# A change to a kernel

A Trainium2 kernel in raw Bass. Each change is traced through the code before it is run; then its result is given, and at the end why.

## The inputs

From the reference program:

~~~python
D_MODEL = 1024
BATCH = 1
SEQ = 1024
DEPTH = 2
PLE_DIM = 256
N_HEADS_DIFF = 4
DIFF_HEAD_DIM = 128
DIFF_HALF = DIFF_HEAD_DIM // 2
N_HEADS_FOX = 4
FOX_HEAD_DIM = 128
DIFF_W = N_HEADS_DIFF * DIFF_HEAD_DIM
FOX_W = N_HEADS_FOX * FOX_HEAD_DIM
MIX_W_EVEN = DIFF_W + FOX_W
EVEN_IN = 3 * DIFF_W + 3 * FOX_W + N_HEADS_FOX
Q_BLOCK = 128
GLA_HEADS = 4
GLA_DK = (D_MODEL // 2) // GLA_HEADS
GLA_DV = D_MODEL // GLA_HEADS
GLA_LOWRANK = 16
GLA_GATE_NORM = 16.0
GLA_CHUNK = 64
MIX_W_ODD = GLA_HEADS * GLA_DV
ODD_IN = 2 * GLA_HEADS * GLA_DK + 2 * GLA_HEADS * GLA_DV + GLA_LOWRANK
D_FF = 4 * D_MODEL
EPS = 1e-6
N_EVEN = (DEPTH + 1) // 2
N_ODD = DEPTH // 2
kernel_name = "hybrid_diff_fox_gla_trunk"
_drawn_inputs = setup_inputs
def setup_inputs(seed: int = 0) -> dict:
    key = jax.random.key(seed)
    ks = jax.random.split(key, 32)
    def nrm(k, shape, scale):
        return jax.random.normal(k, shape, jnp.float32) * scale
    def gain(k, shape):
        return 1.0 + 0.02 * jax.random.normal(k, shape, jnp.float32)
    return {
        "x": nrm(ks[0], (BATCH, SEQ, D_MODEL), 1.0),
        "p": nrm(ks[1], (DEPTH, BATCH, SEQ, PLE_DIM), 1.0),
        "norm_mix": gain(ks[2], (DEPTH, D_MODEL)),
        "norm_mlp": gain(ks[3], (DEPTH, D_MODEL)),
        "norm_ple": gain(ks[4], (DEPTH, D_MODEL)),
        "norm_final": gain(ks[5], (D_MODEL,)),
        "even_w_in": nrm(ks[6], (N_EVEN, D_MODEL, EVEN_IN), D_MODEL ** -0.5),
        "even_b_f": jax.random.uniform(ks[7], (N_EVEN, N_HEADS_FOX), jnp.float32, 1.0, 4.0),
        "lam_q1": nrm(ks[8], (N_EVEN, DIFF_HALF), 0.1),
        "lam_k1": nrm(ks[9], (N_EVEN, DIFF_HALF), 0.1),
        "lam_q2": nrm(ks[10], (N_EVEN, DIFF_HALF), 0.1),
        "lam_k2": nrm(ks[11], (N_EVEN, DIFF_HALF), 0.1),
        "diff_subln": gain(ks[12], (N_EVEN, DIFF_HEAD_DIM)),
        "even_w_o": nrm(ks[13], (N_EVEN, MIX_W_EVEN, D_MODEL), MIX_W_EVEN ** -0.5),
        "odd_w_in": nrm(ks[14], (N_ODD, D_MODEL, ODD_IN), D_MODEL ** -0.5),
        "odd_w_gk": nrm(ks[15], (N_ODD, GLA_LOWRANK, GLA_HEADS * GLA_DK), GLA_LOWRANK ** -0.5),
        "odd_b_gk": nrm(ks[16], (N_ODD, GLA_HEADS * GLA_DK), 0.1),
        "gla_onorm": gain(ks[17], (N_ODD, GLA_DV)),
        "odd_w_o": nrm(ks[18], (N_ODD, MIX_W_ODD, D_MODEL), MIX_W_ODD ** -0.5),
        "w_up": nrm(ks[19], (DEPTH, D_MODEL, D_FF), D_MODEL ** -0.5),
        "w_down": nrm(ks[20], (DEPTH, D_FF, D_MODEL), D_FF ** -0.5),
        "w_ple_gate": nrm(ks[21], (DEPTH, D_MODEL, D_MODEL), D_MODEL ** -0.5),
        "w_ple_proj": nrm(ks[22], (DEPTH, PLE_DIM, D_MODEL), PLE_DIM ** -0.5),
    }
def setup_inputs(seed=0):
    import zlib
    import numpy as np
    out = dict(_drawn_inputs(seed))
    spreads = {}
    factors = {'norm_ple': 49.634,
     'norm_final': 7.282,
     'lam_k1': 8.0,
     'lam_q2': 8.0,
     'diff_subln': 5.114,
     'odd_b_gk': 3.101,
     'gla_onorm': 30.901,
     'norm_mlp': 2.786}
    for name, (base, spread) in spreads.items():
        noise = np.random.default_rng([zlib.crc32(name.encode()), seed]).standard_normal(out[name].shape)
        drawn = base * np.exp(spread * noise) if base else spread * noise
        out[name] = __import__('jax').numpy.asarray(drawn.astype(out[name].dtype))
    for name, factor in factors.items():
        out[name] = (out[name] * factor).astype(out[name].dtype)
    return out
~~~

## The kernel

This version passes the check below. Parts that the changes do not touch are left out, as marked.

~~~python
from contextlib import ExitStack
import concourse.bass as bass
from concourse import mybir
from concourse.alu_op_type import AluOpType as ALU
F32 = mybir.dt.float32
F32R = mybir.dt.float32r
I32 = mybir.dt.int32
ACT = mybir.ActivationFunctionType
AX = mybir.AxisListType.X
ds = bass.ds
P = 128
D = 1024
SEQ = 1024
KT = D // P
HALF = SEQ // 2
NQT = SEQ // P
# ... lines 17 to 26 left out
HEADS = 8
DIFF_HEADS = 4
FIRST_PRODUCTS = 26
GLA_HEADS = 4
DK = 128
DV = 256
LOWRANK = 16
LEVELS = 7
EPS = 1e-6
# ... lines 36 to 42 stand in the diff
O_ORDER = [0, 1, 2, 4, 5, 6, 3, 7]
PANELS_MIX = 1 + 3 * HEADS
# ... lines 45 to 47 left out
GROUPS_LATE = [(0, HALF), (HALF, HALF // 2), (HALF + HALF // 2, HALF // 2)]
# ... lines 49 to 91 left out
    def at(self, add=0):
        v = self.c + add
        for k, r in self.terms:
            v = r * k + v
        return v
    def cols(self, n, scale=None, add=0):
        s = self.times(n if scale is None else scale)
        return ds(s.at(add), n)
class Chain:
    def __init__(self, eng, sem):
        self.eng, self.sem, self.base, self.n = eng, sem, Idx(0), 0
    def link(self, ins):
        self.n += 1
        ins.then_inc(self.sem, 1)
        self.eng.wait_ge(self.sem, self.base.at(self.n))
    def enter(self, reg, steps, start=0):
# ... lines 108 to 126 left out
PLAN = [plan_layer(0), plan_layer(1)]
# ... lines 128 to 141 left out
RAMP = {(15, 2): [(0, 0)], (15, 3): [(0, 1), (0, 2)], (15, 4): [(0, 3), (1, 0)], (15, 5): [(0, 4), (0, 5), (1, 1)],
# ... lines 143 to 146 left out
def taken_in(n, j):
    found = list(RAMP.get((n, j), []))
# ... lines 149 to 186 left out
def build_trunk(nc, x_t, p_t, panels, folds, gains, b_f, lam_vec, g_sub, w_gk, b_gk, g_on, out_t):
# ... lines 188 to 191 left out
    ctx = ExitStack()
    with ctx:
# ... lines 194 to 202 left out
        def sb(name, shape, dt=F32):
            return ctx.enter_context(nc.sbuf_tensor(name, shape, dt))
        def sem(name):
            return ctx.enter_context(nc.semaphore(name))
# ... lines 207 to 231 left out
        v_t, c_row, q_raw, k_raw, lmask_built = m["v_t"], m["c_row"], m["q_raw"], m["k_raw"], m["lmask_built"]
        p_hi = [b_lo[:, KT - 1].rearrange("p (k n) -> p k n", k=2), a_hi[:, 4].rearrange("p (k n) -> p k n", k=2)]
        o_raw1, dec, lev, att = m["o_raw1"], m["dec"], m["lev"], m["att"]
        q_dec, k_dec, k_tok, gl_t, resets = m["q_dec"], m["k_dec"], m["k_tok"], m["gl_t"], m["resets"]
        m = overlay(
            [("h", [P, KT, SEQ], F32)],
            [("q_hi", [P, SEQ], F32R), ("q_lo", [P, SEQ], F32R), ("k_hi", [P, SEQ], F32R),
             ("k_lo", [P, SEQ], F32R), ("v_hi", [P, NQT, P], F32R), ("v_lo", [P, NQT, P], F32R),
             ("prob", [P, 2, SEQ], F32)],
            [("q_t", [P, SEQ], F32), ("k_t", [P, SEQ], F32), ("vg_t", [P, 2, SEQ], F32),
# ... lines 242 to 247 stand in the diff
        whi = sb("whi", [P, 2, KT, P], F32R)
        wlo = sb("wlo", [P, 2, KT, P], F32R)
        rstd = sb("rstd", [P, SEQ])
        m = overlay([("sumsq", [P, 2, HALF], F32)],
                    [("q2_rest", [P, SEQ], F32R)])
        sumsq, q2_rest = m["sumsq"], m["q2_rest"]
        m = overlay([("zt", [P, 2, HALF], F32), ("zs", [P, 2, HALF], F32)],
                    [("cm", [P, SEQ], F32R), ("q1_rest", [P, SEQ], F32R)])
# ... lines 256 to 273 stand in the diff
        GSUB, BF, BGK, GON = 10, 11, 12, 16
        LAM1, LAM2 = 18, 19
        NEG, L, RL = 20, 24, 28
        C2 = 32
        SEL = 36
# ... lines 279 to 281 left out
        gemm_ps = ctx.enter_context(nc.psum_tensor("gemm_ps", [P, 2, HALF], F32))
        s_ps = ctx.enter_context(nc.psum_tensor("s_ps", [P, 2, SEQ], F32))
# ... lines 284 to 300 left out
        gains_loaded, const_loaded, const_ready = sem("gains_loaded"), sem("const_loaded"), sem("const_ready")
        gp_const, lam_exp, ph_ready = sem("gp_const"), sem("lam_exp"), sem("ph_ready")
# ... lines 303 to 306 left out
        scores_ready, negmax_ready, exp_ready, w_ready = (sem("scores_ready"), sem("negmax_ready"),
# ... lines 308 to 311 left out
        pv_ready, o_evacuated = sem("pv_ready"), sem("o_evacuated")
        sub_sq, sub_sum, sub_ms, sub_root, sub_done = (sem("sub_sq"), sem("sub_sum"), sem("sub_ms"),
# ... lines 314 to 319 stand in the diff
        raw_scaled = sem("raw_scaled")
        sig_ready, h_ready, o_gated = sem("sig_ready"), sem("h_ready"), sem("o_gated")
# ... lines 322 to 424 left out
            return {"T1": (b11, b12, b11), "T3": (b12, b12, b22), "T2": (b11, b22, b11), "T4": (b21, b21, b11)}[name]
# ... lines 426 to 431 stand in the diff
            return a_hi[:, k]
        def late_lo(k):
            return a_hi[:, LATE + k]
        def late_bank(n):
            return s_ps[:, n // 2, n % 2 * HALF:n % 2 * HALF + GROUPS_LATE[n][1]]
        def group_cols(t, n):
            return t.rearrange("p h n -> p (h n)")[:, GROUPS_LATE[n][0]:sum(GROUPS_LATE[n])]
        def half_cols(half):
            return slice(half * HALF, (half + 1) * HALF)
# ... lines 441 to 443 left out
        def _(sp):
# ... lines 445 to 456 left out
            for layer, st in enumerate(PLAN):
# ... lines 458 to 465 left out
                def wo_and_residual(o, first):
                    if first and layer == 1:
                        sp.wait_ge(gla_o, GLA_HEADS * NQT)
# ... lines 469 to 472 left out
                    if first and layer == 0:
                        sp.wait_ge(scores_ready, task(Idx(HEADS - 1), NQT - 1, 0, False).at(1))
# ... lines 475 to 484 left out
                if layer == 0:
                    sp.wait_ge(o_evacuated, 4 * HEADS + 1)
# ... lines 487 to 603 left out
        def _(pe):
            def product(out, hi_w, lo_w, hi_x, lo_x, start, stop):
                nc.tensor.matmul(out, hi_w, hi_x, start=start, stop=False, skip_group_check=True)
                nc.tensor.matmul(out, hi_w, lo_x, start=False, stop=False, skip_group_check=True)
                return nc.tensor.matmul(out, lo_w, hi_x, start=False, stop=stop, skip_group_check=True)
# ... lines 609 to 636 left out
            def filler(share, first):
                done = [0]
                def fill(point):
# ... lines 640 to 654 left out
            def attention(hd, diff, share):
                maps = 2 if diff else 1
                if share is NO_SHARE:
                    def fill(point):
# ... lines 659 to 661 left out
                else:
                    fill = filler(share, hd.times(3) + (PLAN[0]["heads"] + 3))
                def scores(i, mp):
                    keys = (i + 1) * P
                    bank_pair = mp if diff else i % 2
                    qs = slice(i * P, (i + 1) * P)
                    for c0 in range(0, keys, HALF):
                        c1 = min(keys, c0 + HALF)
                        out = s_ps[:, bank_pair, c0:c1]
                        if not diff and c0 and i >= 2 and GROUPS[i - 2] == 2:
                            pe.wait_ge(tr_lo, hd.times(GROUPS_HEAD).at(sum(GROUPS[:i - 1])))
                        if diff:
# ... lines 674 to 687 stand in the diff
                        if g == 1:
                            between()
# ... lines 690 to 695 left out
                        row = prob[:, 1, row_place(i, (i + 1) * P)] if diff else prob[:, i % 2]
# ... lines 697 to 700 left out
                def values(c):
                    groups = sum(GROUPS[:2 * c + 2])
                    pe.wait_ge(tr_lo, hd.times(GROUPS_HEAD).at(groups - GROUPS[2 * c + 1] + 1))
                    pe.wait_ge(o_evacuated, hd.times(4).at(c + 1))
                    for j in range(2 * c + 2):
                        if j == 4:
                            pe.wait_ge(tr_lo, hd.times(GROUPS_HEAD).at(groups))
                        q0 = P if j == 2 * c + 1 else 0
# ... lines 709 to 716 stand in the diff
                        pe.wait_ge(q_second_ready, hd.times(2).at(mp + 1))
                    scores(0, mp)
                first_row(0)
                fill(0)
                pe.wait_ge(unit_free, hd.times(6).at(8))
                pe.wait_ge(o_evacuated, hd.times(4).at(1))
                for t in range(NQT):
                    last = nc.tensor.transpose(to_ps[:, t * P:(t + 1) * P], v_t[:, t * P:(t + 1) * P], ident[:])
# ... lines 725 to 727 left out
                fill(1)
                for i in range(NQT):
                    for mp in range(2):
                        if i + 1 < NQT and mp < maps:
                            if diff:
                                pe.wait_ge(exp_ready, task(hd, i, mp, diff).at(1))
                            elif i >= 1:
# ... lines 735 to 740 stand in the diff
                        values(i // 2 - 1)
                    if not diff and i == 1:
                        pe.wait_ge(sub_sq, hd.at(1 - SUB_LAG))
                        for half in range(2):
# ... lines 745 to 757 stand in the diff
                fill = filler(share, first)
                pe.wait_ge(unit_free, v_panel.times(2).at(2))
                if share.units != 8:
                    pe.wait_ge(on_ms, hd.at())
                for t in range(2):
                    for c in range(NQT):
                        last = nc.tensor.transpose(s_ps[:, t, c * P:(c + 1) * P], vg_t[:, t, c * P:(c + 1) * P], ident[:])
                last.then_inc(vtok_sum, 1)
                fill(0)
# ... lines 767 to 952 left out
            def late_sums(n):
# ... lines 954 to 956 left out
                ins = nc.tensor.matmul(out, ones[:], group_cols(sumsq[:], n), start=True, stop=not last,
                                       skip_group_check=True)
                if last:
                    pe.wait_ge(sq_ready, LATE_SQUARES + LATE_UNITS)
                    ins = nc.tensor.matmul(out, ones[:], zs[:, (LATE_UNITS - 1) % 2, 0:size], start=False, stop=True,
                                           skip_group_check=True)
                ins.then_inc(norm_sum, 1)
            for k in range(LATE_UNITS):
                _, c, size = late_tile(k)
# ... lines 966 to 976 left out
        def _(gp):
            steps = Chain(gp, g_step)
            gp.dma_start(gcol[:], gains).then_inc(gains_loaded, 16)
            gp.dma_start(colc[:, GSUB:GSUB + 1], g_sub).then_inc(const_loaded, 16)
# ... lines 981 to 987 stand in the diff
                                               base=0, pattern=[[-1, P]], channel_multiplier=1))
            steps.link(nc.gpsimd.memset(colc[:, SEL:SEL + DIFF_HEADS], 0.0))
            for row in (0, LOW_ROW):
# ... lines 991 to 998 stand in the diff
                gp.wait_ge(sq_ready, a.at(1))
                return a
            def tile_squares(n, o, first):
                for half in range(2):
                    a = add_squares(n, o, half)
                    if first:
                        if n >= 1:
                            gp.wait_ge(norm_sum, 2 * n)
                        nc.gpsimd.tensor_copy(sumsq[:, half], zs[:, half]).then_inc(sq_added, 1)
# ... lines 1008 to 1153 left out
        def _(act):
# ... lines 1155 to 1157 left out
            def w_hi(p):
# ... lines 1159 to 1163 left out
                A(whi[:, p.parity], wraw[:, p.parity], ACT.Copy).then_inc(w_hi_ready, 1)
            def finish(n, o, half, next_hi):
# ... lines 1166 to 1169 left out
                if next_hi is not None:
                    A(next_hi[:, o.cols(1), half_cols(half)].rearrange("p a n -> p (a n)"), src, ACT.Copy,
                      scale=gcol[:, o.cols(1, add=KT * n)]).then_inc(x_hi_ready, 1)
                A(zs[:, half], src, ACT.Square).then_inc(sq_ready, 1)
            def ln_exp_tables():
                nc.scalar.preload_act_table_set("natural_log_exp_and_others")
            def norm_root_of(n, src=s_ps[:, 0]):
                for half in range(2):
                    act.wait_ge(norm_sum, 2 * n + half + 1)
                    r = rstd[:, half_cols(half)]
                    A(r, src[:, half_cols(half)], ACT.Ln, scale=1.0 / D, bias=eps).then_inc(norm_ms, 1)
                    act.wait_ge(norm_ms, 2 * n + half + 1)
                    A(r, r, ACT.Exp, scale=-0.5).then_inc(norm_root, 1)
# ... lines 1183 to 1193 left out
            def split_q(mp):
                own = map_rows(mp)
                A(q_twice[mp][own], q_raw[own], ACT.Copy).then_inc(qk_hi_ready, 1)
            def second_q(mp):
                own, other = map_rows(mp), map_rows(1 - mp)
                A(q_twice[mp][other], q_raw[own], ACT.Copy).then_inc(q_second_ready, 1)
            def split_qk(hd, diff):
                if not diff:
                    act.wait_ge(unit_free, hd.times(6).at(6))
                    A(q_hi[:], q_raw[:], ACT.Copy).then_inc(qk_hi_ready, 1)
                    A(k_hi[:], k_raw[:], ACT.Copy).then_inc(qk_hi_ready, 1)
# ... lines 1205 to 1209 left out
            def split_gates(hd):
                A(cm[0:GATE_ROWS], c_row[0:GATE_ROWS], ACT.Copy,
                  scale=colc[0:GATE_ROWS, hd.cols(1, add=SEL - DIFF_HEADS)]).then_inc(cm_hi_ready, 1)
            def split_o(src, o, halves=(0, 1)):
                for half in halves:
                    A(a_hi[:, o.cols(1), half_cols(half)].rearrange("p a n -> p (a n)"),
                      src[:, o.cols(1), half_cols(half)].rearrange("p a n -> p (a n)"),
                      ACT.Copy).then_inc(x_hi_ready, 1)
            def attention(hd, diff, share, following, next_diff):
# ... lines 1219 to 1224 left out
                def exps(i, mp):
                    n = (i + 1) * P
# ... lines 1227 to 1233 stand in the diff
                act.wait_ge(vt_ready, hd.at(1))
                A(v_hi[:].rearrange("p a n -> p (a n)"), to_ps[:], ACT.Copy).then_inc(v_hi_ready, 1)
                if not diff:
                    A(v_t[:], o_raw[:, hd.cols(1, scale=1, add=-SUB_LAG)].rearrange("p a n -> p (a n)"),
# ... lines 1238 to 1241 left out
                for i in range(NQT):
# ... lines 1243 to 1245 left out
                    if diff:
                        n, c = (i + 1) * P, RL + 2 * (i % 2)
                        act.wait_ge(coef_ready, hd.times(2 * NQT).at(2 * i + 1))
                        row = prob[:, 0, row_place(i, n)]
                        A(row, row, ACT.Copy, scale=colc[:, c:c + 1]).then_inc(scaled_ready, 1)
# ... lines 1251 to 1263 left out
                    for g in range(GROUPS[i]):
                        n = min(4, i + 1 - 4 * g)
                        act.wait_ge(tr_ready, hd.times(GROUPS_HEAD).at(done + 1))
                        A(pt_hi[:, 4 * g:4 * g + n, (i % 2) * P:(i % 2 + 1) * P],
                          turned(i, g, diff)[:, 0:n * P].rearrange("p (j q) -> p j q", q=P),
                          ACT.Copy).then_inc(tr_hi, 1)
                        done += 1
                        if ahead and g == 0:
# ... lines 1272 to 1277 stand in the diff
                            last = A(v_t[:, half_cols(half)], s_ps[:, half, HALF:SEQ], ACT.Ln, scale=1.0 / P, bias=eps)
                        last.then_inc(sub_ms, 1)
                        act.wait_ge(sub_ms, hd.at(1 - SUB_LAG))
                        A(v_t[:], v_t[:], ACT.Exp, scale=-0.5).then_inc(sub_root, 1)
                    take(4 * i + 5)
                    if ahead:
                        split_k(hd + 1, 1)
                        split_q(1)
# ... lines 1286 to 1293 stand in the diff
                        split_o(o_raw, Idx(O_ORDER[i]))
                take(len(share.counts))
                if last_head:
                    act.wait_ge(o_evacuated, 4 * HEADS + 1)
                    split_o(o_raw, Idx(O_ORDER[KT - 1]))
            def log_sigmoid_part(x, t):
                steps.link(A(t, x, ACT.Abs))
                steps.link(A(t, t, ACT.Exp, scale=-1.0))
                return A(t, t, ACT.Ln, bias=colc[0:x.shape[0], ONE:ONE + 1])
# ... lines 1303 to 1305 left out
            def output_gate(p, halves=(0, 1), tables=True):
                for half in halves:
                    act.wait_ge(unit_free, p.times(2).at(half + 1))
                    A(zs[:, half], zt[:, half], ACT.Sigmoid).then_inc(sig_ready, 1)
                if tables:
                    ln_exp_tables()
            def gla_head(hd, share, first, following):
# ... lines 1313 to 1322 left out
                for e in range(LEVELS + 2):
                    act.wait_ge(dec_in, hd.times(LEVELS + 2).at(e + 1))
                    if e > LEVELS:
                        A(lev[:], lev[:], ACT.Exp).then_inc(dec_exp, 1)
                    elif e == LEVELS:
                        A(dec[:], b_cum[:], ACT.Exp)
                        A(colc[:, EB:EB + NQT], b_cum[:, P - 1:SEQ:P], ACT.Exp).then_inc(dec_exp, 1)
                    else:
                        A(dec[:], dec[:], ACT.Exp).then_inc(dec_exp, 1)
# ... lines 1332 to 1334 left out
                A(k_tok[:], to_ps[:], ACT.Copy).then_inc(ktok_ready, 1)
# ... lines 1336 to 1349 left out
                A(dec[:], s_ps[:, 0], ACT.Ln, scale=1.0 / DV, bias=eps).then_inc(on_ms, 1)
                act.wait_ge(on_ms, hd.at(1))
                A(dec[:], dec[:], ACT.Exp, scale=-0.5).then_inc(on_root, 1)
# ... lines 1353 to 1357 left out
            def rest_of_layer(layer):
# ... lines 1359 to 1453 left out
                def next_hi(o, half):
# ... lines 1455 to 1462 left out
                    A(b_hi[:, o, half_cols(half)], piece(o, half), ACT.Copy,
                      scale=g(st["norm"] + 2, o)).then_inc(x_hi_ready, 1)
# ... lines 1465 to 1591 left out
            def late_w_hi(k):
# ... lines 1593 to 1595 left out
                A(late_hi(k), wraw[:, n % 2].rearrange("p k m -> p (k m)"), ACT.Copy).then_inc(w_hi_ready, 1)
            def late_gates():
                def gate(k):
# ... lines 1599 to 1601 left out
                    A(zs[:, k % 2, 0:size], zt[:, k % 2, 0:size], ACT.Sigmoid).then_inc(sig_ready, 1)
                def square(k):
                    o, c, size = late_tile(k)
                    act.wait_ge(h_ready, 16 + 2 * (KT - LATE) + k + 1)
                    A(zs[:, k % 2, 0:size], h[:, o, c:c + size], ACT.Square).then_inc(sq_ready, 1)
                def root(n):
# ... lines 1608 to 1611 left out
                    A(r, late_bank(n), ACT.Ln, scale=1.0 / D, bias=eps).then_inc(norm_ms, 1)
                    act.wait_ge(norm_ms, 2 * 6 + n + 1)
                    A(r, r, ACT.Exp, scale=-0.5).then_inc(norm_root, 1)
# ... lines 1615 to 1633 left out
            def first_hi(o, half):
                act.wait_ge(x_first if (o, half) == (0, 0) else x_loaded[o], 16)
                A(a_hi[:, o, half_cols(half)], h[:, o, half_cols(half)], ACT.Copy,
                  scale=gcol[:, o:o + 1]).then_inc(x_hi_ready, 1)
# ... lines 1638 to 1644 left out
                    square_first(o - 1, half)
                    first_hi(o, half)
# ... lines 1647 to 1656 stand in the diff
            A(colc[:, LAM1:LAM1 + 2], colc[:, LAM1:LAM1 + 2], ACT.Exp).then_inc(lam_exp, 1)
            w_hi(Idx(3))
            act.wait_ge(fl_ready, 1)
            log_sigmoid_part(prob[0:GATE_ROWS, 0], prob[0:GATE_ROWS, 1]).then_inc(fl_log, 1)
# ... lines 1661 to 1697 left out
        def _(dve):
            steps = Chain(dve, v_step)
            V = nc.vector
            def w_lo(p):
# ... lines 1702 to 1704 left out
                if isinstance(p.at(), int) and p.at() == PLAN[1]["mix"]:
                    raw, split = (t[:, p.parity].rearrange("p k (g c) -> p k g c", c=2 * LOWRANK)[:, :, :, LOWRANK:]
                                  for t in (wraw, whi))
                    V.tensor_tensor(split, raw, split, ALU.subtract).then_inc(w_lo_ready, 1)
                    return
                V.tensor_tensor(wlo[:, p.parity], wraw[:, p.parity], whi[:, p.parity],
                                ALU.subtract).then_inc(w_lo_ready, 1)
            def tile_of(t, o, half):
                return t[:, o.cols(1), half_cols(half)].rearrange("p a n -> p (a n)")
            def split_lo(n, o, half, x, hi, lo):
                dve.wait_ge(x_hi_ready, x.at(1))
                V.scalar_tensor_tensor(tile_of(lo, o, half), tile_of(h, o, half), gcol[:, o.cols(1, add=KT * n)],
                                       tile_of(hi, o, half), ALU.mult, ALU.subtract).then_inc(x_lo_ready, 1)
# ... lines 1718 to 1738 left out
            def q_rest_of(mp):
                own = map_rows(mp)
                V.tensor_tensor(q_rest[mp][own], q_raw[own], q_twice[mp][own],
                                ALU.subtract).then_inc(qk_lo_ready, 1)
            def split_qk(hd, diff):
# ... lines 1744 to 1748 left out
                for n, (raw, hi, lo) in enumerate(((q_raw, q_hi, q_lo), (k_raw, k_hi, k_lo))):
                    dve.wait_ge(qk_hi_ready, hd.times(2).at(n + 1))
                    V.tensor_tensor(lo[:], raw[:], hi[:], ALU.subtract).then_inc(qk_lo_ready, 1)
            def split_gates(hd):
                dve.wait_ge(cm_hi_ready, hd.at(1 - DIFF_HEADS))
                low = slice(LOW_ROW, GATE_ROWS)
                V.scalar_tensor_tensor(cm[low], c_row[low], colc[low, hd.cols(1, add=SEL - DIFF_HEADS)],
                                       cm[low], ALU.mult, ALU.subtract).then_inc(cm_lo_ready, 1)
            def split_o(src, x, o, halves=(0, 1)):
                for n, half in enumerate(halves):
                    dve.wait_ge(x_hi_ready, x.at(n + 1))
                    V.tensor_tensor(tile_of(a_lo, o, half), tile_of(src, o, half), tile_of(a_hi, o, half),
                                    ALU.subtract).then_inc(x_lo_ready, 1)
# ... lines 1762 to 1768 left out
            def attention(hd, diff, share, following, next_diff):
# ... lines 1770 to 1773 left out
                ahead = following and next_diff
                def negmax(i, mp):
# ... lines 1776 to 1783 stand in the diff
                                  to_ps[:, HALF:HALF + 256]).then_inc(o_evacuated, 1)
                for mp in range(maps):
                    negmax(0, mp)
                dve.wait_ge(v_hi_ready, hd.at(1))
                V.tensor_tensor(v_lo[:].rearrange("p a n -> p (a n)"), to_ps[:], v_hi[:].rearrange("p a n -> p (a n)"),
                                ALU.subtract).then_inc(v_lo_ready, 1)
# ... lines 1790 to 1810 left out
                for i in range(NQT):
# ... lines 1812 to 1814 left out
                    if last_head and i:
                        if O_ORDER[i - 1] == DIFF_HEADS - 1:
                            dve.wait_ge(sub_done, DIFF_HEADS)
                        split_o(o_raw, Idx(x_o + 2 * (i - 1)), Idx(O_ORDER[i - 1]))
                    if diff:
# ... lines 1820 to 1822 left out
                        V.scalar_tensor_tensor(prob[:, 1, at], prob[:, 1, at], colc[:, C2 + c + 1:C2 + c + 2],
                                               prob[:, 0, at], ALU.mult, ALU.add).then_inc(w_ready, 1)
# ... lines 1825 to 1833 left out
                    for g in range(GROUPS[i]):
# ... lines 1835 to 1837 left out
                        q = slice((i % 2) * P, (i % 2 + 1) * P)
                        V.tensor_tensor(pt_lo[:, 4 * g:4 * g + n, q],
                                        turned(i, g, diff)[:, 0:n * P].rearrange("p (j q) -> p j q", q=P),
# ... lines 1841 to 1853 stand in the diff
                        V.scalar_tensor_tensor(o, o, colc[:, GSUB:GSUB + 1], v_t[:], ALU.mult,
# ... lines 1855 to 1866 left out
                if last_head:
                    dve.wait_ge(o_evacuated, 4 * HEADS + 1)
# ... lines 1869 to 1892 left out
            def evacuate_gate(hd, p, u):
                t, half = u // 2, u % 2
                dve.wait_ge(unit_ready, p.times(2).at(half + 1))
                V.tensor_tensor(zt[:, half], bank(half), rstd[:, half_cols(half)], ALU.mult).then_inc(unit_free, 1)
# ... lines 1897 to 1904 left out
            def keep_gate(p, u):
                half = u % 2
                dve.wait_ge(unit_ready, p.times(2).at(half + 1))
                V.tensor_tensor(zt[:, half], bank(half), rstd[:, half_cols(half)], ALU.mult).then_inc(unit_free, 1)
                if half:
                    for hf in range(2):
                        dve.wait_ge(sig_ready, SIG_MIX1 + 4 * (GLA_HEADS - 1) + hf + 1)
# ... lines 1912 to 2039 left out
            def rest_of_layer(layer):
# ... lines 2041 to 2084 left out
                        V.scalar_tensor_tensor(C11, b["A"], 0.0, rstd[:, half_cols(0)], ALU.max,
                                               ALU.mult).then_inc(fold_read, 1)
# ... lines 2087 to 2116 left out
                        V.tensor_tensor(u2, b["A"], u2, ALU.add).then_inc(fold_read, 1)
# ... lines 2118 to 2127 left out
                        V.tensor_tensor(out, b["A" if j == 2 else "E" if j == 6 else "D"], out, ALU.add).then_inc(fold_read, 1)
# ... lines 2129 to 2324 left out
                    return
                w_lo(Idx(st["tail"] + 8))
# ... lines 2327 to 2334 stand in the diff
            w_lo(Idx(0))
            total = sumsq[:].rearrange("p h n -> p (h n)")
# ... lines 2337 to 2342 left out
            for o in range(KT):
# ... lines 2344 to 2346 left out
                    w_lo(Idx(1))
                if o >= 2:
# ... lines 2349 to 2354 stand in the diff
            V.tensor_reduce(colc[:, LAM1:LAM1 + 2], k_raw[:, 256:384].rearrange("p (t n) -> p t n", t=2), AX,
                            ALU.add).then_inc(const_ready, 1)
            w_lo(Idx(2))
            dve.wait_ge(ph_ready, 1)
            V.memset(q1_rest[64:128].bitcast(F32), 0.0)
            V.memset(cm[:].bitcast(F32), 0.0)
            norm_scale(0)
            V.memset(q2_rest[0:64].bitcast(F32), 0.0)
# ... lines 2363 to 2370 left out
            V.tensor_scalar(prob[0:F, 0], prob[0:F, 0], colc[0:F, BF:BF + 1], None, ALU.add).then_inc(fl_ready, 1)
# ... lines 2372 to 2377 left out
            for u in range(2, 4):
                evacuate_raw(Idx(0), u, s_ps[:, 1, half_cols(u % 2)])
            dve.wait_ge(fl_log, 1)
            log_sigmoid(prob[0:F, 0], prob[0:F, 1], 1.0)
            steps.link(V.memset(prob[0:F, 0], 1.0))
            V.tensor_tensor_scan(c_row[0:F], prob[0:F, 0], prob[0:F, 1], 0.0, ALU.mult,
                                 ALU.add).then_inc(fl_done, 1)
            for mp in range(2):
                k_rest_of(Idx(0), mp)
# ... lines 2387 to 2392 stand in the diff
            for hd in range(DIFF_HEADS, HEADS):
# ... lines 2394 to 2410 stand in the diff
            steps.link(V.memset(resets[:], 1.0))
            steps.link(V.memset(resets[:, 0:SEQ:P], 0.0))
# ... lines 2413 to 2416 left out
            gk_start(Idx(0), s_ps[:, 1])
# ... lines 2418 to 2438 left out
            def take(k):
                _, c, size = late_tile(k)
# ... lines 2441 to 2463 left out
def kernel(**inputs):
# ... lines 2465 to 2489 left out
    for hd in range(HEADS):
# ... lines 2491 to 2503 left out
    arrays = {
# ... lines 2505 to 2509 left out
        "b_f": twice(a["even_b_f"].reshape(1, DIFF_HEADS)).T,
        "lam_vec": np.concatenate([a["lam_q1"], a["lam_k1"], a["lam_q2"], a["lam_k2"]]),
        "g_sub": a["diff_subln"].reshape(P, 1),
        "w_gk": np.concatenate([a["odd_w_gk"][0]] * (P // LOWRANK)),
        "b_gk": a["odd_b_gk"].reshape(GLA_HEADS, DK).T,
        "g_on": a["gla_onorm"].reshape(2, P).T,
# ... lines 2516 to 2522 stand in the diff
    build_trunk(nc, *args)
# ... lines 2524 to 2526 left out
~~~

## The check

Each version is built for the chip and then run in the instruction-level simulator with its race detector on. The run must end, and the outputs must be finite and agree with the reference within bounds. A version can fail by a data race, a semaphore race, a deadlock, NaN or inf, wrong values, a read of memory that it has not written, or a refusal by the build. The simulator fills memory that was never written with NaN and refuses most reads of bytes that still belong to an earlier tile.

## Change 1, to the kernel above

~~~diff
--- before.py
+++ after.py
@@ -36,7 +36,8 @@
 SIG_MIX1 = 2 * KT
 SIG_GATE1 = SIG_MIX1 + 4 * GLA_HEADS
 LAM_INIT = 0.8 - 0.6 * 1.0
-MASKED = -1.0e30
+MASKED = 1.0e30
+HUGE = 3.0e38
 LOW_ROW = 32
 GATE_ROWS = LOW_ROW + DIFF_HEADS
 SUB_LAG = DIFF_HEADS
@@ -242,6 +243,7 @@
              ("v_tok", [P, NQT, DV], F32), ("b_cum", [P, SEQ], F32), ("lmask", [P, 8, P], F32)],
         )
         h, prob = m["h"], m["prob"]
+        bias_even, edge_even = (ctx.enter_context(nc.sbuf_tensor(n, [P, SEQ], F32)) for n in ("bias_even", "edge_even"))
         q_hi, q_lo, k_hi, k_lo, v_hi, v_lo = (m[n] for n in ("q_hi", "q_lo", "k_hi", "k_lo", "v_hi", "v_lo"))
         q_t, k_t, vg_t, v_tok, b_cum, lmask = (m[n] for n in ("q_t", "k_t", "vg_t", "v_tok", "b_cum", "lmask"))
         wraw = sb("wraw", [P, 2, KT, P])
@@ -256,18 +258,15 @@
         zt, zs, cm, q1_rest = m["zt"], m["zs"], m["cm"], m["q1_rest"]
         ones = sb("ones", [P, P])
         ident = sb("ident", [P, P])
-        ident_r = sb("ident_r", [P, P], F32R)
-        mask_f = zt[:, 0, 0:P]
         q_twice, q_rest, k_pair = (q_hi, q_lo), (q1_rest, q2_rest), (k_hi, k_lo)
-        mask_r = sb("mask_r", [P, P], F32R)
-        negones_r = sb("negones_r", [P, P], F32R)
+        mask_row = sb("mask_row", [P, SEQ])
+        ones_r = sb("ones_r", [P, P], F32R)
         gcol = sb("gcol", [P, 7 * KT])
         colc = sb("colc", [P, 64])
         state = sb("state", [P, 2, DV])
-        wgk_all = sb("wgk_all", [P, GLA_HEADS * DK])
+        wgk_all = k_raw[:, HALF:HALF + GLA_HEADS * DK]
         wgk_r = sb("wgk_r", [P, GLA_HEADS * DK], F32R)
         wgk_h = sb("wgk_h", [P, DK], F32R)
-        gl_r = sb("gl_r", [P, SEQ], F32R)
         lam_in = k_raw[:, 0:256]
         QS = 0
         ONE, NEGLAM = 8, 9
@@ -314,6 +313,7 @@
                                                        sem("sub_root"), sem("sub_done"))
         fl_ready, fl_log, fl_done = sem("fl_ready"), sem("fl_log"), sem("fl_done")
         cm_hi_ready, cm_lo_ready = sem("cm_hi_ready"), sem("cm_lo_ready")
+        bias_sum, bias_copied, edge_made = sem("bias_sum"), sem("bias_copied"), sem("edge_made")
         h_loaded = [sem("h_loaded0"), sem("h_loaded1")]
         h_spilled, p_loaded, out_stored = sem("h_spilled"), sem("p_loaded"), sem("out_stored")
         p_hi_ready, p_lo_ready = sem("p_hi_ready"), sem("p_lo_ready")
@@ -426,6 +426,8 @@
         def row_place(i, n):
             first = HALF * (i % 2) if i < 4 else 0
             return slice(first, first + n)
+        def gate_bias(hd):
+            return tuple(t[:].rearrange("p h n -> p (h n)") for t in (zs, sumsq)) if hd % 2 else (bias_even[:], edge_even[:])
         def turned(i, g, diff):
             return s_ps[:, i % 2, HALF:SEQ] if g and not diff else to_ps[:, 0:HALF]
         def late_hi(k):
@@ -674,14 +676,11 @@
                             k_both = k_pair[mp][:, c0:c1]
                             nc.tensor.matmul(out, q_twice[mp][:, qs], k_both, start=True, stop=False,
                                              skip_group_check=True)
-                            nc.tensor.matmul(out, q_rest[mp][:, qs], k_both, start=False, stop=False,
-                                             skip_group_check=True)
+                            last = nc.tensor.matmul(out, q_rest[mp][:, qs], k_both, start=False, stop=True,
+                                                    skip_group_check=True)
                         else:
-                            product(out, q_hi[:, qs], q_lo[:, qs], k_hi[:, c0:c1], k_lo[:, c0:c1], True, False)
-                            nc.tensor.matmul(out, negones_r[:], cm[:, c0:c1], start=False,
-                                             stop=False, skip_group_check=True)
-                    nc.tensor.matmul(s_ps[:, bank_pair, i * P:keys], ident_r[:], mask_r[:], start=False,
-                                     stop=True, skip_group_check=True).then_inc(scores_ready, 1)
+                            last = product(out, q_hi[:, qs], q_lo[:, qs], k_hi[:, c0:c1], k_lo[:, c0:c1], True, True)
+                    last.then_inc(scores_ready, 1)
                 def transposes(i, done, between):
                     pe.wait_ge(w_ready, hd.times(NQT).at(i + 1))
                     for g in range(GROUPS[i]):
@@ -709,8 +708,16 @@
                         last = product(to_ps[:, HALF + q0:HALF + 256], v_hi[:, j], v_lo[:, j],
                                        pt_hi[:, j, q0:256], pt_lo[:, j, q0:256], j == 0, j == 2 * c + 1)
                     last.then_inc(pv_ready, 1)
-                if not diff:
-                    pe.wait_ge(cm_lo_ready, hd.at(1 - DIFF_HEADS))
+                bias_ahead = DIFF_HEADS <= hd.at() + 1 < HEADS
+                def bias_sums():
+                    n = hd.at() + 1 - DIFF_HEADS
+                    pe.wait_ge(cm_lo_ready, n + 1)
+                    if not diff:
+                        pe.wait_ge(sub_ms, hd.at(1 - SUB_LAG))
+                    for half in range(2):
+                        last = nc.tensor.matmul(s_ps[:, half, HALF:SEQ], ones_r[:], cm[:, half_cols(half)],
+                                                start=True, stop=True)
+                    last.then_inc(bias_sum, 1)
                 def first_row(mp):
                     pe.wait_ge(qk_lo_ready, hd.times(2).at(mp + 1 if diff else 2))
                     if diff:
@@ -735,6 +742,9 @@
                                 pe.wait_ge(exp_ready, task(hd, i - 1, 0, diff).at(1))
                             if not diff and i == 3:
                                 pe.wait_ge(sub_ms, hd.at(1 - SUB_LAG))
+                            if bias_ahead and i == 3:
+                                pe.wait_ge(bias_copied, hd.at() + 2 - DIFF_HEADS)
+                                pe.wait_ge(edge_made, hd.at() + 2 - DIFF_HEADS)
                             scores(i + 1, mp)
                         fill(4 * i + mp + 2)
                     if i >= 2 and i % 2 == 0:
@@ -745,13 +755,15 @@
                             last = nc.tensor.matmul(s_ps[:, half, HALF:SEQ], ones[:], v_t[:, half_cols(half)],
                                                     start=True, stop=True)
                         last.then_inc(sub_sum, 1)
+                    if bias_ahead and i == 2:
+                        bias_sums()
                     transposes(i, sum(GROUPS[:i]), lambda: fill(4 * i + 4))
                     fill(4 * i + 5)
                 values(3)
             def gk_sums(hd, out=to_ps):
                 pe.wait_ge(gk_w, hd.at(1))
                 for half in range(2):
-                    last = nc.tensor.matmul(out[:, half_cols(half)], wgk_h[:], gl_r[:, half_cols(half)],
+                    last = nc.tensor.matmul(out[:, half_cols(half)], wgk_h[:], q2_rest[:, half_cols(half)],
                                             start=True, stop=True)
                 last.then_inc(gk_sum, 1)
             def gla_head(hd, share, first, v_panel, following):
@@ -981,7 +993,7 @@
             gp.dma_start(colc[0:GATE_ROWS, BF:BF + 1], b_f).then_inc(const_loaded, 16)
             gp.dma_start(colc[:, BGK:BGK + GLA_HEADS], b_gk).then_inc(const_loaded, 16)
             gp.dma_start(colc[:, GON:GON + 2], g_on).then_inc(const_loaded, 16)
-            gp.dma_start(wgk_all[:], w_gk).then_inc(const_loaded, 16)
+            gp.dma_start(wgk_all, w_gk).then_inc(const_loaded, 16)
             gp.dma_start(lam_in, lam_vec.rearrange("a n -> (a n)").partition_broadcast(P)).then_inc(const_loaded, 16)
             steps.link(nc.gpsimd.memset(ident[:], 0.0))
             steps.link(nc.gpsimd.affine_select(out=ident[:], in_=ident[:], compare_op=ALU.not_equal, fill=1.0,
@@ -991,8 +1003,9 @@
                 sel = colc[:, SEL:SEL + DIFF_HEADS]
                 steps.link(nc.gpsimd.affine_select(out=sel, in_=sel, compare_op=ALU.not_equal, fill=1.0, base=-row,
                                                    pattern=[[-1, DIFF_HEADS]], channel_multiplier=1))
-            steps.link(nc.gpsimd.memset(mask_f, 0.0))
-            nc.gpsimd.affine_select(out=mask_f, in_=mask_f, compare_op=ALU.is_ge, fill=MASKED,
+            steps.link(nc.gpsimd.memset(mask_row[:], 0.0))
+            diagonal = mask_row[:, SEQ - P:SEQ]
+            nc.gpsimd.affine_select(out=diagonal, in_=diagonal, compare_op=ALU.is_ge, fill=MASKED,
                                     base=0, pattern=[[-1, P]], channel_multiplier=1).then_inc(gp_const, 1)
             def add_squares(n, o, half):
                 a = o.times(2) + (16 * n + half)
@@ -1227,7 +1240,7 @@
                     act.wait_ge(negmax_ready, task(hd, i, mp, diff).at(1))
                     pair = mp if diff else i % 2
                     c = 2 * (i % 2) + mp
-                    A(prob[:, pair, row_place(i, n) if diff else slice(0, n)], s_ps[:, pair, 0:n], ACT.Exp, bias=colc[:, NEG + c:NEG + c + 1],
+                    A(prob[:, pair, row_place(i, n) if diff else slice(0, n)], s_ps[:, pair, 0:n], ACT.Exp, scale=-1.0, bias=colc[:, NEG + c:NEG + c + 1],
                       accum_out=colc[:, L + c:L + c + 1]).then_inc(exp_ready, 1)
                 for mp in range(maps):
                     exps(0, mp)
@@ -1272,6 +1285,10 @@
                             second_q(0)
                     if 3 <= i < NQT - 1 and diff:
                         exps(i + 1, 1)
+                    if i == 2 and DIFF_HEADS <= hd.at() + 1 < HEADS:
+                        act.wait_ge(bias_sum, hd.at() + 2 - DIFF_HEADS)
+                        bias, _ = gate_bias(hd.at() + 1)
+                        A(bias.rearrange("p (a n) -> p a n", a=2), s_ps[:, :, HALF:SEQ], ACT.Copy).then_inc(bias_copied, 1)
                     if i == 1 and not diff:
                         act.wait_ge(sub_sum, hd.at(1 - SUB_LAG))
                         for half in range(2):
@@ -1286,8 +1303,8 @@
                         second_q(1)
                     elif i + 1 == NQT and following:
                         split_qk(hd + 1, next_diff)
-                        if not diff:
-                            split_gates(hd + 1)
+                        if hd.at() + 2 < HEADS:
+                            split_gates(hd + 2)
                     if last_head and i < KT - 1:
                         if O_ORDER[i] == DIFF_HEADS - 1:
                             act.wait_ge(sub_done, DIFF_HEADS)
@@ -1647,10 +1664,8 @@
             for half in range(2):
                 square_first(KT - 1, half)
             act.wait_ge(gp_const, 1)
-            A(ident_r[:], ident[:], ACT.Copy)
-            A(mask_r[:], mask_f, ACT.Copy)
             act.wait_ge(const_ready, 1)
-            A(negones_r[:], ones[:], ACT.Copy, scale=-1.0).then_inc(ph_ready, 1)
+            A(ones_r[:], ones[:], ACT.Copy).then_inc(ph_ready, 1)
             w_hi(Idx(2))
             norm_root_of(0)
             act.wait_ge(const_ready, 2)
@@ -1776,8 +1791,22 @@
                     n = (i + 1) * P
                     dve.wait_ge(scores_ready, task(hd, i, mp, diff).at(1))
                     c = NEG + 2 * (i % 2) + mp
-                    V.tensor_reduce(colc[:, c:c + 1], s_ps[:, mp if diff else i % 2, 0:n], AX, ALU.max,
-                                    negate=True).then_inc(negmax_ready, 1)
+                    if diff:
+                        row = s_ps[:, mp, 0:n]
+                        V.tensor_tensor_reduce(row, row, mask_row[:, SEQ - n:SEQ], 1.0, HUGE, ALU.add, ALU.min,
+                                               colc[:, c:c + 1]).then_inc(negmax_ready, 1)
+                        return
+                    bias, edge = gate_bias(hd.at())
+                    if i == 0:
+                        dve.wait_ge(bias_copied, hd.at(1 - DIFF_HEADS))
+                    found = HUGE
+                    if i:
+                        row = s_ps[:, i % 2, 0:i * P]
+                        found = colc[:, c + 1:c + 2]
+                        steps.link(V.tensor_tensor_reduce(row, row, bias[:, 0:i * P], 1.0, HUGE, ALU.add, ALU.min, found))
+                    row = s_ps[:, i % 2, i * P:n]
+                    V.tensor_tensor_reduce(row, row, edge[:, i * P:n], 1.0, found, ALU.add, ALU.min,
+                                           colc[:, c:c + 1]).then_inc(negmax_ready, 1)
                 def evacuate(c):
                     dve.wait_ge(pv_ready, hd.times(4).at(c + 1))
                     V.tensor_copy(o_raw[:, hd.cols(1), c * 256:(c + 1) * 256].rearrange("p a n -> p (a n)"),
@@ -1841,13 +1870,20 @@
                                         pt_hi[:, 4 * g:4 * g + n, q], ALU.subtract).then_inc(tr_lo, 1)
                         if ahead and i + 1 == NQT and g == 0:
                             k_rest_of(hd + 1, 0)
+                    if i == 2 and DIFF_HEADS <= hd.at() + 1 < HEADS:
+                        dve.wait_ge(bias_sum, hd.at() + 2 - DIFF_HEADS)
+                        _, edge = gate_bias(hd.at() + 1)
+                        V.tensor_tensor(edge.rearrange("p (a b n) -> p a b n", a=2, n=P),
+                                        s_ps[:, :, HALF:SEQ].rearrange("p a (b n) -> p a b n", n=P),
+                                        mask_row[:, SEQ - P:SEQ].rearrange("p (a b n) -> p a b n", a=1, b=1).to_broadcast([P, 2, 4, P]),
+                                        ALU.add).then_inc(edge_made, 1)
                     take(4 * i + 5)
                     if diff and 3 <= i < NQT - 1:
                         coefficients(i + 1)
                     if i + 1 == NQT and following and not ahead:
                         split_qk(hd + 1, next_diff)
-                        if not diff:
-                            split_gates(hd + 1)
+                        if hd.at() + 2 < HEADS:
+                            split_gates(hd + 2)
                     if not diff and i == 3:
                         dve.wait_ge(sub_root, hd.at(1 - SUB_LAG))
                         o = o_raw[:, hd.cols(1, add=-SUB_LAG)].rearrange("p a n -> p (a n)")
@@ -2327,8 +2363,8 @@
                 for o in range(3, KT):
                     gate(Idx(o))
             V.memset(ones[:], 1.0).then_inc(const_ready, 1)
-            V.memset(colc[:, QS:QS + DIFF_HEADS], 64 ** -0.5).then_inc(o_evacuated, 1)
-            V.memset(colc[:, QS + DIFF_HEADS:QS + HEADS], 128 ** -0.5)
+            V.memset(colc[:, QS:QS + DIFF_HEADS], -(64 ** -0.5)).then_inc(o_evacuated, 1)
+            V.memset(colc[:, QS + DIFF_HEADS:QS + HEADS], -(128 ** -0.5))
             V.memset(colc[:, EPSC:EPSC + 1], EPS)
             steps.link(V.memset(colc[:, ONE:ONE + 1], 1.0))
             dve.wait_ge(gains_loaded, 16)
@@ -2349,6 +2385,9 @@
                     first_add(o - 1)
             first_add(KT - 1)
             dve.wait_ge(const_loaded, 16 * 6)
+            steps.link(V.tensor_copy(wgk_r[:], wgk_all))
+            for rows in (slice(P // 4, P // 2), slice(3 * P // 4, P)):
+                steps.link(V.tensor_tensor(wgk_r[rows], wgk_all[rows], wgk_r[rows], ALU.subtract))
             for t in range(2):
                 steps.link(V.tensor_tensor(k_raw[:, 256 + t * 64:256 + (t + 1) * 64], lam_in[:, 2 * t * 64:(2 * t + 1) * 64],
                                            lam_in[:, (2 * t + 1) * 64:(2 * t + 2) * 64], ALU.mult))
@@ -2387,6 +2426,7 @@
                 q_rest_of(mp)
                 evacuate_raw(Idx(0), 4 + mp)
             split_gates(Idx(DIFF_HEADS))
+            dve.wait_ge(gp_const, 1)
             for hd in range(DIFF_HEADS):
                 attention(Idx(hd), True, DIFF_SHARE, True, hd < DIFF_HEADS - 1)
             dve.wait_ge(masks_stored, 16)
@@ -2394,17 +2434,14 @@
                 attention(Idx(hd), False, FOX_SHARE if hd < HEADS - 1 else NO_SHARE, hd < HEADS - 1, False)
             rest_of_layer(0)
             st = PLAN[1]
-            steps.link(V.tensor_copy(wgk_r[:], wgk_all[:]))
-            for rows in (slice(P // 4, P // 2), slice(3 * P // 4, P)):
-                V.tensor_tensor(wgk_r[rows], wgk_all[rows], wgk_r[rows], ALU.subtract)
             norm_scale(st["norm"])
             for half in range(2):
                 dve.wait_ge(unit_ready, 2 * st["mix"] + half + 1)
                 V.tensor_tensor(gl_t[:, half_cols(half)], bank(half), rstd[:, half_cols(half)],
                                 ALU.mult).then_inc(unit_free, 1)
             dve.wait_ge(unit_free, 2 * st["mix"] + 2)
-            steps.link(V.tensor_copy(gl_r[:], gl_t[:]))
-            V.tensor_tensor(gl_r[P // 2:P], gl_t[P // 2:P], gl_r[P // 2:P], ALU.subtract)
+            steps.link(V.tensor_copy(q2_rest[:], gl_t[:]))
+            V.tensor_tensor(q2_rest[P // 2:P], gl_t[P // 2:P], q2_rest[P // 2:P], ALU.subtract)
             V.tensor_copy(wgk_h[:], wgk_r[:, 0:DK]).then_inc(gk_w, 1)
             w_lo(Idx(st["mix"] + 2))
             V.memset(att[:], 0.0)
@@ -2516,7 +2553,7 @@
     }
     arrays = {k: np.ascontiguousarray(v) for k, v in arrays.items()}
     assert arrays["panels"].shape == (PANELS, P, D)
-    nc = bacc.Bacc("TRN2", target_bir_lowering=False, num_devices=1, dynamic_dma_scratch_size=8192)
+    nc = bacc.Bacc("TRN2", target_bir_lowering=False, num_devices=1, dynamic_dma_scratch_size=4096)
     args = [nc.dram_tensor(k, v.shape, mybir.dt.from_np(v.dtype), kind="ExternalInput").ap()
             for k, v in arrays.items()]
     args.append(nc.dram_tensor("out_t", [KT, P, SEQ], F32, kind="ExternalOutput").ap())
~~~

### Trace

1. Hunks in order.
- Constants: `MASKED` becomes +1e30; `HUGE` is 3e38.
- New `bias_even` and `edge_even`, 4 KiB per partition each.
- `ident_r`, `mask_r`, `negones_r`, `gl_r` and `mask_f` go. `mask_row` (4 KiB) and `ones_r` come. `wgk_all` becomes `k_raw[:, 512:1024]`.
- New semaphores `bias_sum`, `bias_copied`, `edge_made`; new helper `gate_bias`.
- PE: scores lose the gate and mask matmuls. `bias_sums` writes `s_ps[:, half, HALF:SEQ]` at i == 2. `scores(4)` gets two waits. `gk_sums` reads `q2_rest`.
- Pool: the mask is built in `mask_row`.
- ACT: exp with `scale=-1.0`, a bias copy at i == 2, `split_gates(hd + 2)`, and `ones_r`.
- DVE: `negmax` by `tensor_tensor_reduce`, the edge add, `split_gates(hd + 2)`, negative `QS`, early `wgk_r`, a `gp_const` wait, and `gl` into `q2_rest`.
- Host: DMA scratch goes from 8192 to 4096.

2. Sign algebra. Negative `QS` makes each score -s. DVE forms -s + mask and takes the minimum, which is -max(s). ACT computes exp(-(-s) + (-max)) = exp(s - max). A masked element gives exp(-1e30) = 0. For the gated heads the old term was -c_j inside s; now `ones_r` times `cm` gives +c_j, added to -s. The signs agree.

3. Does anything else use `QS`? `colc[:, QS...]` is read only in lines left out, so another use is not visible. The printed comments and lines show it only as the eight head scales.

4. Mask layout. `affine_select` with `is_ge`, base 0, pattern -1 keeps p - j >= 0 and fills 1e30 above the diagonal. For row block i, n = 128(i+1), and `mask_row[:, SEQ - n:SEQ]` ends in the diagonal block: i = 0 gives only that block, i = 3 gives 384 zeros then the block, i = 7 the whole row. The memset is linked before the select. `dve.wait_ge(gp_const, 1)` stands before the first attention head, so the bytes are written before being read.

5. Operands. `tensor_tensor_reduce` has one PSUM input and one SBUF input, writes fp32 to PSUM, and accumulates into `colc`. The Trainium skill's PSUM page allows VectorE at most one tensor input from PSUM and requires 4-byte writes; both hold. For i >= 1 in a gated head the first reduction goes to `c + 1` under `steps.link`, then seeds the second. With mp = 0 the columns are 21 and 23, which the gated heads leave unused.

6. Gate pipeline counts. The first `split_gates` is head 4. On DVE the later ones sit under `not ahead`, so heads 0 to 2 skip them. Head 3 splits 5, head 4 splits 6, head 5 splits 7, and head 6 fails `8 < 8`. `cm_lo_ready` reaches 1 to 4. `bias_sums` in head 3 waits for 1, in head 4 for 2, in head 6 for 4. On ACT the deciding loop lines 1243 to 1245 are left out; the `elif` follows `if ahead`, matching DVE.

7. Can `cm` be overwritten early? In head 3, ACT waits `bias_sum` >= 1 at i == 2 before the copy, and `split_gates(5)` comes at i == 7. So PE's read of `cm` has completed. `ones_r` is ordered before PE: DVE waits `ph_ready` before it can raise `cm_lo_ready`, on which PE waits.

8. Upper banks of `s_ps`. At i == 2 PE has issued `scores(3)`, 512 keys, the lower bank only. `bias_sums` then fills the two upper banks. In heads 4 to 6 the sub-norm used those banks at i == 1, and `pe.wait_ge(sub_ms, ...)` orders that read first. `scores(4)`, the next writer, waits `bias_copied` and `edge_made`, values hd - 2 (1 in head 3, 4 in head 6). For the earlier head's row 7, `exp_ready` precedes the weights PE transposed. All writes are ordered.

9. Is there a bank conflict between the two readers? ACT reads `s_ps[:, :, HALF:SEQ]` into `bias`, and DVE reads the same banks for `edge`. Both wait only on `bias_sum`; nothing orders one behind the other. The Trainium skill's PSUM page says ScalarE-read against VectorE-read on one bank and quadrant raises the collision on silicon. These are two reads, though, so no value depends on their order, and a race detector over memory needs a write. Whether this one also flags reads is not shown. The doubt stays open.

10. Deadlock? At i == 2 PE waits `sub_ms`, raised by ACT in i == 1 after `transposes(1)`, which PE has issued. ACT and DVE at i == 2 need `bias_sum`, issued before `transposes(2)`. PE's wait at i == 3 needs only those i == 2 instructions. No cycle appears.

11. Odd heads: `zs` shares bytes with `q1_rest`, and `sumsq` with `q2_rest`. They are written first in head 4, after `bias_sum`, so all of PE's diff scores are finished. Head 7's bias written in head 6 follows head 5's reads, since ACT waited on head 5's `negmax_ready`. DVE's read of `edge` follows scores that waited `edge_made`. After head 7, ACT's squares into `zs` come after ACT's final `exps`, which waited for DVE. Closed.

12. `wgk_all` in `k_raw[:, 512:1024]` avoids `lam_in` (0:256) and its products (256:384). `const_loaded` counts six DMAs, 96, awaited before the linked copies. Head 0's later raw evacuation follows them on DVE.

13. `gl` in `q2_rest`: `norm_scale(st["norm"])` precedes the write, so PE has read `sumsq`. The printed next users of `sumsq` are the layer 1 residual squares, behind `gla_o`, after `gk_sums(3)`. Any other use inside the gated linear heads is left out.

14. Space: added 4096 × 3 + 512 = 12800 bytes; removed 512 × 3 + 2048 + 4096 = 7680; scratch gives 4096 back if counted per partition. Growth is 1024 bytes; the total cannot be formed. The smaller scratch need not break the few Pool DMAs printed.

15. Weighing: the values, counts and overwrites close. The riskiest access is the pair of unordered reads of the upper banks in step 9; the write side is closed by the `bias_copied` and `edge_made` waits before `scores(4)`. Since both are reads, a pass is the more likely forecast, with B the main alternative.

Verdict before the run: it passes the check (chance of passing: 60 in 100).

### Result

The version failed with a data race.

~~~text
PsumBankConflict: PSUM bank conflict (core 0): DVE READ(s_ps) and the earlier Activation READ(s_ps) both use PSUM bank 3, partitions 0-31, and nothing orders them: the earlier instruction is Activation instruction #213 and engine DVE is only synchronized with Activation instructions through #212.
Prior Instruction I-15561 : ACT Activation wait:S[bias_sum]>=1 out=[dt.float32@bias_even_set:[[1024, 128], [1, 1024]]] in=[dt.float32@s_ps_set+512:[[2048, 128], [1024, 2], [1, 512]], 0, 1, 0] func=ActivationFunctionType.Copy  update:S[bias_copied]++1
Current Instruction I-20107 : DVE TensorTensor wait:S[bias_sum]>=1 out=[dt.float32@edge_even_set:[[1024, 128], [1, 1024]]] in=[dt.float32@s_ps_set+512:[[2048, 128], [1024, 2], [1, 512]], dt.float32@mask_row_set+896:[[1024, 128], [0, 2], [0, 4], [1, 128]]] op=AluOpType.add  update:S[edge_made]++1
~~~

## Trying a fix

Step 9 left this doubt open: Activation instruction #213, the `bias_copied` copy, and the DVE `edge_made` add both read bank 3 of `s_ps` after only `bias_sum` >= 1. DVE knows Activation through #212. The add has to wait for that copy.

~~~diff
--- before.py
+++ after.py
@@ -1873,4 +1873,5 @@
                     if i == 2 and DIFF_HEADS <= hd.at() + 1 < HEADS:
                         dve.wait_ge(bias_sum, hd.at() + 2 - DIFF_HEADS)
+                        dve.wait_ge(bias_copied, hd.at() + 2 - DIFF_HEADS)
                         _, edge = gate_bias(hd.at() + 1)
                         V.tensor_tensor(edge.rearrange("p (a b n) -> p a b n", a=2, n=P),
~~~

The copy raises `bias_copied` on completion, to 1 in head 3 and 4 in head 6, so each edge add follows its copy and the two reads cannot overlap. The copy waits for PE's `bias_sum` and never for `edge_made`, so no cycle appears in printed lines. No space is added. The remaining risk is a fault the early stop hid, in the gated heads or in later use of `sumsq` and `q2_rest`; a pass is more likely. Chance of passing: 79 in 100.

The patched version passed the check.

The run confirms that waiting for `bias_copied` before the edge add removes the conflict, and no second fault appeared in the simulator; the patched version was not run on a chip. The patch cures the fault. It gives up the overlap of the two reads of the upper banks and keeps the whole change. The older `bias_sum` wait beside it is now redundant, since the copy itself follows `bias_sum`.

## Why change 1 failed

The deciding rule, in the message and on the Trainium skill's PSUM page, is per bank and quadrant, and covers reads against reads. A shared producer semaphore orders both readers after PE, but not one after the other.

Before the change this pair did not exist: PE added the gate and mask terms into the scores itself, and ACT's `exps` waited for `negmax_ready`, raised by the DVE instruction on the same row.

On a chip, overlapping reads would do harm: the page measured ScalarE-read with VectorE-read raising `PSUM_COLLISION`, with colliding readers mostly getting wrong data. This kernel on a chip: not run.

The trace in hindsight. Step 9 found the exact pair and the rule, then left it: "a race detector over memory needs a write. Whether this one also flags reads is not shown." That took a bank conflict for a data hazard between accesses. The step's "no value depends on their order" is no defence either, since by the page it cites colliding reads return wrong data. Two `wait_ge(bias_sum, ...)` lines with no wait between ACT and DVE settled it.

Step 15 then turned the open doubt into a pass because "both are reads". Step 8's "All writes are ordered" was true but asked too little of PSUM.

Step 13 rests the safety of the write to `q2_rest` on `norm_scale(st["norm"])`; its body is not printed, so that was assumed. The patched version passed with that write in place. Step 11's aliasing claim holds by the printed `overlay` lists. The counts in step 6 recount correctly: `cm_lo_ready` 1 to 4, and PE waits of 1 to 4 in heads 3 to 6.

To carry over. When a change lets ScalarE and VectorE both read one PSUM bank after the same producer semaphore, look for a wait that orders one engine behind the other; two reads of one bank and quadrant conflict just as a read and a write do.
